# A change to a kernel

A Trainium2 kernel in Tile. Each change is traced through the code before it is run; then its result is given, and at the end why.

## The inputs

From the reference program:

~~~python
D_MODEL = 1024
BATCH = 1
SEQ = 256
DEPTH = 2
N_HEADS = 8
N_KV_HEADS = 2
HEAD_DIM = 64
Q_PER_KV = N_HEADS // N_KV_HEADS
ATTN_WIDTH = N_HEADS * HEAD_DIM
KV_WIDTH = N_KV_HEADS * HEAD_DIM
N_BRANCH = 3
CMP_LEN = 32
CMP_STRIDE = 16
CMP_HIDDEN = 128
SEL_LEN = 64
SEL_TOPK = 16
N_LOCAL_SEL = 2
WINDOW = 512
Q_BLOCK = 64
CONV_WIDTH = D_MODEL // 2
CONV_KERNEL = 31
MIX_WIDTH = ATTN_WIDTH + CONV_WIDTH
IN_WIDTH = ATTN_WIDTH + 6 * KV_WIDTH + N_HEADS * N_BRANCH + 2 * CONV_WIDTH
ROPE_THETA = 500000.0
ROPE_DIM = HEAD_DIM // 4
D_FF = 7 * D_MODEL // 2
N_EXPERTS = 8
TOP_K = 2
MOE_BLOCK = 128
EPS = 1e-6
MEM_LEN = 256
MLA_HEADS = 6
MLA_NOPE = 64
MLA_ROPE = 32
MLA_V = 64
MLA_Q_RANK = 256
MLA_KV_RANK = 128
ROPE_THETA_2 = 10000.0
DIFF_HEADS = 6
DIFF_HD = 32
MOBA_HEADS = 4
MOBA_HD = 64
MOBA_BLOCK = 256
MOBA_TOPK = 3
MOBA_Q_CHUNK = 32
Q_BLOCK_2 = 128
CROSS_HEADS = 4
CROSS_HD = D_MODEL // CROSS_HEADS
D_FF_2 = 4 * D_MODEL
NEG = -1e30
N_ALIBI = DIFF_HEADS + MOBA_HEADS
def setup_inputs(seed=0):
    out = dict(first_inputs(seed))
    for name, value in second_inputs(seed + 1).items():
        if name != "x":
            out[name + "_2"] = value
    return out
def setup_inputs(seed=0):
    import zlib
    import numpy as np
    out = dict(_drawn_inputs(seed))
    spreads = {}
    factors = {'q_norm_g': 4.873,
     'k_norm_g': 3.84,
     'cmp_pos_k': 6.464,
     'attn_norm_2': 4.487,
     'mla_q_norm_2': 8.0,
     'mla_kv_norm_2': 8.0,
     'diff_lambda_q1_2': 5.278,
     'diff_lambda_k1_2': 8.0,
     'diff_sub_norm_2': 7.083,
     'cross_norm_2': 8.0,
     'mem_norm_2': 8.0,
     'mlp_norm_2': 2.89,
     'final_norm_2': 2.845}
    for name, (base, spread) in spreads.items():
        noise = np.random.default_rng([zlib.crc32(name.encode()), seed]).standard_normal(out[name].shape)
        drawn = base * np.exp(spread * noise) if base else spread * noise
        out[name] = jnp.asarray(drawn.astype(out[name].dtype))
    for name, factor in factors.items():
        out[name] = (out[name] * factor).astype(out[name].dtype)
    return out
~~~

## The kernel

This version passes the check below. Parts that the changes do not touch are left out, as marked.

~~~python
import math
from collections import deque
from contextlib import ExitStack, nullcontext
import numpy as np
import concourse.bass as bass
import concourse.tile as tile
from concourse import mybir
from concourse._compat import with_exitstack
from concourse.masks import make_identity
import concourse._compat as _compat
def _warn_once_fixed(msg, *args, **kwargs):
    pass
# ... lines 13 to 18 left out
FT = mybir.dt.float32
FR = mybir.dt.float32r
I32 = mybir.dt.int32
AF = mybir.ActivationFunctionType
OP = mybir.AluOpType
AX = mybir.AxisListType
PSUM = bass.MemoryType.PSUM
S = 256
D = 1024
HD = 64
NCMP = 15
# ... lines 30 to 60 left out
        self.n, self.hi, self.lo, self.raw = n, hi, lo, raw
class Stream:
    RAW, SPL, LAG = 4, 5, 1
# ... lines 64 to 86 left out
    def load(self):
        while self.nd < len(self.todo) and self.live < self.RAW:
            name, c = self.todo[self.nd]
            u, w = self.spec(name)
            t = self.pool.tile([128, 2048], FT, name="raw", tag="raw", bufs=self.RAW)
# ... lines 92 to 101 left out
    def pump(self, lag=None):
# ... lines 103 to 106 left out
        while self.nu < len(self.order) and self.nu < self.nf + self.SPL - lag:
            name, i, raw = self.order[self.nu]
# ... lines 109 to 112 left out
            if raw:
# ... lines 114 to 116 left out
            src = self.chunks[key][:, (i % u) * w:(i % u + 1) * w]
            hi = self.pool.tile([128, 1024], FR, name="whi", tag="whi", bufs=self.SPL)
            lo = self.pool.tile([128, 1024], FR, name="wlo", tag="wlo", bufs=self.SPL)
            self.nc.scalar.activation(hi[:, :w], src, AF.Copy)
# ... lines 121 to 123 left out
            eng.tensor_tensor(lo[:, :w], src, hi[:, :w].bitcast(FT), op=OP.subtract)
            self.split[self.nu] = Unit(self.nu, hi, lo, None)
            self.nu += 1
            self.ended(key)
    def take(self, name, i, raw=False):
        if self.recording:
            self.order.append((name, i, raw))
            return Unit(0, Any_(), Any_(), Any_())
        assert self.order[self.nt] == (name, i, raw), (self.order[self.nt], name, i)
        self.pump(1)
        if self.nu <= self.nt:
            self.pump(0)
        assert self.nu > self.nt, (name, i)
        x = self.split.pop(self.nt)
        x.key = name, i // self.spec(name)[0]
        self.nt += 1
        return x
    def free(self, x):
        if self.recording:
            return
        assert x.n == self.nf
        self.nf += 1
        if x.raw is not None:
            self.ended(x.key)
        self.pump()
class Kernel:
    def __init__(self, ctx, tc, nc, a, order):
        self.tc, self.nc, self.a = tc, nc, a
        self.mock = order is None
        self.big = ctx.enter_context(tc.tile_pool(name="big", bufs=1))
        self.st = Stream(nc, self.big, a, order)
# ... lines 155 to 166 stand in the diff
    def fill(self, n, after):
        todo = [self.fq.popleft() for i in range(min(n, len(self.fq)))]
        with nullcontext() if self.mock else self.tc.issue_after(after.ins):
            for f in todo:
                f()
    def consts(self, ctx):
        nc, a = self.nc, self.a
        c = ctx.enter_context(self.tc.tile_pool(name="consts", bufs=1))
        self.c = c
        self.x = [c.tile([128, D], FT, name=f"x{t}") for t in range(2)]
        for t in range(2):
            nc.sync.dma_start(self.x[t], a["x"][t * 128:(t + 1) * 128])
        self.load_gain()
        self.st.pump()
        self.ident = c.tile([128, 128], FT, name="ident")
        if not self.mock:
            make_identity(nc, self.ident)
        self.mexp = c.tile([128, 24], FT, name="mexp")
        nc.vector.memset(self.mexp, -0.5)
    def consts2(self):
# ... lines 187 to 189 left out
        nc.gpsimd.affine_select(self.cm[:, 128:], self.cm[:, 128:], pattern=[[-1, 128]],
                                compare_op=OP.is_ge, fill=BIG, base=0, channel_multiplier=1)
        self.mc = c.tile([128, 2, NCMP], FT, name="mc")
        nc.gpsimd.memset(self.mc, 0.0)
        for t in range(2):
            nc.gpsimd.affine_select(self.mc[:, t], self.mc[:, t], pattern=[[-16, NCMP]],
                                    compare_op=OP.is_ge, fill=BIG, base=128 * t - 31,
# ... lines 197 to 199 left out
        nc.gpsimd.affine_select(self.rv[:, 0:1], self.rv[:, 0:1], pattern=[[0, 1]],
                                compare_op=OP.is_ge, fill=0.0, base=-31, channel_multiplier=1)
        self.before = c.tile([128, 128], FT, name="before")
        nc.gpsimd.memset(self.before, 1.0)
        nc.gpsimd.affine_select(self.before, self.before, pattern=[[1, 128]],
                                compare_op=OP.is_gt, fill=0.0, base=0, channel_multiplier=-1)
        self.ones = c.tile([128, 128], FT, name="ones")
        nc.gpsimd.memset(self.ones, 1.0)
        self.slot = c.tile([128, 128], FT, name="slot")
        nc.gpsimd.iota(self.slot, pattern=[[1, 128]], base=0, channel_multiplier=0,
                       allow_small_or_imprecise_dtypes=True)
# ... lines 211 to 216 left out
    def column(self, name, srcs):
# ... lines 218 to 220 left out
        for t, (src, n) in enumerate(srcs):
            nc.scalar.dma_start(ti[:n, t:t + 1], src)
            nc.vector.tensor_copy(tf[:n, t:t + 1], ti[:n, t:t + 1])
        return tf
    def rope_table(self, name, pos, P, half, theta):
# ... lines 226 to 261 left out
            g = self.big.tile([128, D], FT, name="gB", tag="gB", bufs=1)
# ... lines 263 to 273 left out
    def rstd(self, ss, n, inv, name="rs"):
        nc = self.nc
        ms = self.small([128, 24], name + "m")
        rs = self.small([128, 24], name)
# ... lines 278 to 282 left out
    def norm_rows(self, xt, g, ahead=None):
        nc = self.nc
        ss = self.small([128, 2], "nss")
        ms = self.small([128, 1], "nrm")
        r = self.small([128, 1], "nr")
        xn = self.big.tile([128, D], FT, name="xn", tag="xn", bufs=2)
        hs = [slice(h * 512, (h + 1) * 512) for h in range(2)]
        with self.tc.high_priority(offset=self.AHEAD if ahead is None else ahead):
# ... lines 291 to 297 left out
    def pair(self, pool, shape, name, bufs=1):
        return (pool.tile(shape, FR, name=name + "h", tag=name + "h", bufs=bufs),
                pool.tile(shape, FR, name=name + "l", tag=name + "l", bufs=bufs))
    def split(self, dst, idx, src):
        hi, lo = dst[0][idx], dst[1][idx]
        self.nc.scalar.activation(hi, src, AF.Copy)
        self.nc.vector.tensor_tensor(lo, src, hi.bitcast(FT), op=OP.subtract)
    def transposed(self, xn, hT, t, ahead=None):
        nc = self.nc
        with self.tc.high_priority(offset=self.AHEAD if ahead is None else ahead):
            for h in range(2):
                p = self.ps("tr")
# ... lines 310 to 314 left out
    def norm(self, xs, gname, tag="hT"):
        g = self.gain(gname)
        hT = self.pair(self.big, [128, 8, S], tag)
        for t in range(2):
            xn = self.norm_rows(xs[t], g)
            self.transposed(xn, hT, t)
        self.load_gain()
        return hT
    def mm3(self, out, L, R, start, stop):
        mm = self.nc.tensor.matmul
        mm(out, L[0], R[0], start=start, stop=False)
        mm(out, L[0], R[1], start=False, stop=False)
        mm(out, L[1], R[0], start=False, stop=stop)
    def ws(self, out, name, i, hT):
        u = self.st.take(name, i)
        for k in range(8):
            sl = slice(k * 128, (k + 1) * 128)
            W = (u.hi[:, sl], u.lo[:, sl])
            self.mm3(out, W, (hT[0][:, k], hT[1][:, k]), k == 0, k == 7)
        self.st.free(u)
    def wm(self, outs, name, i0, hT, n, kper, kn=8):
        for i in range(kn // kper):
            u = self.st.take(name, i0 + i)
            for kc in range(kper):
                k = i * kper + kc
                sl = slice(kc * n, (kc + 1) * n)
                for t, o in enumerate(outs):
                    tk = slice(t * 128, (t + 1) * 128)
                    self.mm3(o, (hT[0][:, k, tk], hT[1][:, k, tk]), (u.hi[:, sl], u.lo[:, sl]),
                             k == 0, k == kn - 1)
            self.st.free(u)
    def out_proj(self, name, mT):
        for h in range(2):
            o = [self.ps("acc") for t in range(2)]
            self.wm(o, name, 4 * h, mT, 512, 2)
            for t in range(2):
                xs = self.x[t][:, h * 512:(h + 1) * 512]
                self.nc.vector.tensor_tensor(xs, o[t], xs, op=OP.add)
    def rope(self, view, tab, n, half, P=128):
        nc = self.nc
        cs, sn = tab
        m1 = self.small([128, 192], "rm1", 2)
        m2 = self.small([128, 192], "rm2", 2)
        m1, m2 = (m[:P, :n * 2 * half].rearrange("p (n d) -> p n d", n=n) for m in (m1, m2))
        nc.vector.tensor_tensor(m1, view, cs[:P, None, :].to_broadcast([P, n, 2 * half]), op=OP.mult)
        nc.vector.tensor_tensor(m2[:, :, :half], view[:, :, half:], sn[:P, None, :half].to_broadcast([P, n, half]), op=OP.mult)
        nc.vector.tensor_tensor(m2[:, :, half:], view[:, :, :half], sn[:P, None, half:].to_broadcast([P, n, half]), op=OP.mult)
        nc.vector.tensor_tensor(view, m1, m2, op=OP.add)
    def mixer1(self, l):
        nc, a = self.nc, self.a
        L = str(l)
        with ExitStack() as cx:
            w = cx.enter_context(self.tc.tile_pool(name="mix" + L, bufs=1, reuse_waits="tile"))
            gt = w.tile([128, 768], FT, name="gt")
            nc.scalar.dma_start(gt, self.row("gqk" + L, 768))
            gcm = w.tile([128, 128], FT, name="gcm")
            nc.scalar.dma_start(gcm, self.row("gcm" + L, 128))
            cw = w.tile([128, 4, 31], FT, name="cw")
            nc.scalar.dma_start(cw, a["conv_w" + L])
            cv = w.tile([128, 12], FT, name="cv")
            nc.scalar.dma_start(cv, a["conv_v" + L])
            cpos = w.tile([128, 2, 16], FT, name="cpos")
            nc.scalar.dma_start(cpos, a["cmp_pos" + L])
            w2 = w.tile([128, 2, HD], FT, name="w2")
            nc.scalar.dma_start(w2, a["cmp_w2" + L])
            hT = self.norm(self.x, "an" + L)
            if l == 0:
                self.consts2()
# ... lines 383 to 413 stand in the diff
                    nc.tensor.transpose(p[:, j * 128:(j + 1) * 128], qk[:, 2 * j:2 * j + 2].rearrange("p h d -> p (h d)"), self.ident)
                nc.scalar.activation(qT[t], p.rearrange("p (j q) -> p j q", j=4), AF.Copy)
# ... lines 416 to 447 stand in the diff
            kcT = w.tile([128, NCMP], FT, name="kcT")
            vc = w.tile([128, 128], FT, name="vc")
            for kv in range(2):
                c2 = w.tile([128, 2, S], FT, name="c2", tag="t2", bufs=3)
                for g in range(2):
                    src = pc[g * HD:(g + 1) * HD, kv * S:(kv + 1) * S]
                    nc.scalar.activation(c2[:HD, g], src, AF.Copy)
                    nc.scalar.activation(c2[HD:, g, :S - 1], src[:, 1:], AF.Copy)
                B = w.tile([128, 16, 2, NCMP], FT, name="B", bufs=1)
                if self.mock:
                    src = Any_()
                else:
                    v = c2[:, :, :]
                    src = bass.AP(tensor=v.tensor, offset=v.offset, ap=[v.ap[0], [2, 16], [S, 2], [16, NCMP]])
                for g in range(2):
# ... lines 463 to 476 stand in the diff
                    nc.vector.tensor_copy(vc[:NCMP], p[:NCMP, :128])
                    continue
                sq = self.small([128, 2, HD], "csq", 1)
                nc.scalar.activation(sq[:NCMP], p[:NCMP, :128].rearrange("p (g d) -> p g d", g=2), AF.Square)
                ss = self.small([128, 2], "css", 1)
                nc.vector.tensor_reduce(ss[:NCMP], sq[:NCMP], axis=AX.X, op=OP.add)
                rs = self.rstd(ss[:NCMP], (NCMP, 2), 1.0 / HD, "cr")
                kc = self.small([128, 2, HD], "kc", 1)
                nc.vector.tensor_tensor(kc[:NCMP], p[:NCMP, :128].rearrange("p (g d) -> p g d", g=2),
# ... lines 486 to 492 stand in the diff
            mT = self.pair(self.big, [128, 8, S], "hT")
# ... lines 494 to 499 stand in the diff
                self.grain("sc", 2)
            self.conv_end(w, acc, cv, mT)
            self.wo_half("wo" + L, o, mT, 1)
            self.add(o)
    def wo_half(self, name, o, mT, part):
        for h in range(2):
            for i in range(2 * part, 2 * part + 2):
                u = self.st.take(name, 4 * part + 2 * h + i - 2 * part)
                for kc in range(2):
                    k = 2 * i + kc
                    sl = slice(kc * 512, (kc + 1) * 512)
                    for t in range(2):
                        tk = slice(t * 128, (t + 1) * 128)
                        self.mm3(o[t][h], (mT[0][:, k, tk], mT[1][:, k, tk]), (u.hi[:, sl], u.lo[:, sl]), k == 0, k == 7)
                self.st.free(u)
    def attend1(self, w, t, qT, kT, V, gates):
        nc = self.nc
        nk = 128 * (t + 1)
        gv = gates[:, t].rearrange("p (h b) -> p h b", b=3)
        po = self.ps("o")
        for g in range(2):
            nm = self.small([128, 4, 2], "nm")
# ... lines 522 to 528 stand in the diff
                for b in range(2):
                    mark = nc.vector.tensor_tensor_reduce(P[:, b, :nk], p[:, b * nk:(b + 1) * nk], self.cm[:, 256 - nk:], 1.0, 3e38,
                                                          OP.add, OP.min, nm[:, j, b:b + 1])
                self.fill(self.F1, mark)
                for b in range(2):
                    nc.scalar.activation(P[:, b, :nk], P[:, b, :nk], AF.Exp, bias=nm[:, j, b:b + 1], scale=-1.0,
                                         accum_out=sm[:, j, b:b + 1])
# ... lines 536 to 545 stand in the diff
                for kc in range(t + 1):
                    p = self.ps("tr")
                    for j in range(4):
                        nc.tensor.transpose(p[:, j * 128:(j + 1) * 128], Ps[j][:, b, kc * 128:(kc + 1) * 128], self.ident)
                    T = w.tile([128, 512], FT, name="PT", bufs=4)
                    nc.scalar.activation(T, p, AF.Copy)
                    nc.tensor.matmul(po[g * HD:(g + 1) * HD], V[:, kc, b, g * HD:(g + 1) * HD], T, start=first, stop=False)
                    first = False
        return po
    def attend_cmp(self, w, t, qT, kcT, vc, gates, po, mT):
        nc = self.nc
        sc = w.tile([128, 2, 4, NCMP], FT, name="sc", bufs=2)
        for g in range(2):
            p = self.ps("tr")
            for j in range(4):
                nc.tensor.matmul(p[:, j * 16:j * 16 + NCMP], qT[g * HD:(g + 1) * HD, j], kcT[g * HD:(g + 1) * HD], start=True, stop=True)
            nc.vector.tensor_tensor(sc[:, g], p[:, :64].rearrange("p (j n) -> p j n", j=4)[:, :, :NCMP],
                                    self.mc[:, t, None, :].to_broadcast([128, 4, NCMP]), op=OP.add)
        s8 = sc.rearrange("p g j n -> p (g j) n")
        m = self.small([128, 8], "cm8")
        nc.vector.tensor_reduce(m, s8, axis=AX.X, op=OP.min)
        nc.vector.tensor_tensor(s8, m[:, :, None].to_broadcast([128, 8, NCMP]), s8, op=OP.subtract)
        nc.scalar.activation(s8, s8, AF.Exp)
        dn = self.small([128, 8], "cd8")
        nc.vector.tensor_reduce(dn, s8, axis=AX.X, op=OP.add)
        nc.vector.tensor_scalar(dn, dn, TINY, None, op0=OP.max)
        nc.vector.reciprocal(dn, dn)
        gv = gates[:, t].rearrange("p (h b) -> p h b", b=3)
        nc.vector.scalar_tensor_tensor(dn, dn, self.rv[:, t:t + 1], gv[:, :, 0], op0=OP.mult, op1=OP.mult)
        mark = nc.vector.tensor_tensor(s8, s8, dn[:, :, None].to_broadcast([128, 8, NCMP]), op=OP.mult)
        for g in range(2):
            p = self.ps("tr")
            for j in range(4):
                nc.tensor.transpose(p[:NCMP, j * 128:(j + 1) * 128], sc[:, g, j], self.ident)
            T = w.tile([128, 512], FT, name="PTc", tag="t2", bufs=3)
            nc.scalar.activation(T[:NCMP], p[:NCMP], AF.Copy)
            nc.tensor.matmul(po[g * HD:(g + 1) * HD], vc[:NCMP, g * HD:(g + 1) * HD], T[:NCMP], start=False, stop=True)
        self.split(mT, (slice(None), slice(0, 4), slice(t * 128, (t + 1) * 128)), po.rearrange("p (j q) -> p j q", j=4))
        return mark
    def conv_end(self, w, acc, cv, mT):
        nc = self.nc
        pb = [self.ps("sc") for j in range(2)]
        pt = [pb[j // 2][:, (j % 2) * S:(j % 2 + 1) * S] for j in range(4)]
        for t in range(2):
            p = self.ps("tr")
            for j in range(4):
                nc.tensor.transpose(p[:, j * 128:(j + 1) * 128], acc[:, j, t * 128:(t + 1) * 128], self.ident)
            st = self.small([128, 6], "bst")
            nc.vector.bn_stats(st, p)
            mv = self.small([128, 2], "bmv")
            nc.vector.bn_aggr(mv, st)
            rs = self.rstd(mv[:, 1:2], (None, 1), 1.0, "lr")
            y = w.tile([128, 512], FT, name="ly", tag="t2", bufs=3)
            nc.vector.tensor_scalar(y, p, mv[:, 0:1], rs, op0=OP.subtract, op1=OP.mult)
            for j in range(4):
                nc.tensor.transpose(pt[j][:, t * 128:(t + 1) * 128], y[:, j * 128:(j + 1) * 128], self.ident)
        for j in range(4):
            y = self.small([128, S], "sg", 2)
            nc.scalar.activation(y, pt[j], AF.Silu, scale=cv[:, 4 + j:5 + j], bias=cv[:, 8 + j:9 + j])
            self.split(mT, (slice(None), 4 + j), y)
    def ffn(self, l):
        nc = self.nc
        hT = self.norm(self.x, f"fn{l}")
        self.grain("sc")
        with ExitStack() as cx:
            w = cx.enter_context(self.tc.tile_pool(name=f"ffn{l}", bufs=1, reuse_waits="tile"))
            y = [[self.ps(("acc", "o")[t]) for h in range(2)] for t in range(2)]
# ... lines 613 to 615 left out
                p = self.ps(("sc", "tr")[f % 2])
# ... lines 617 to 632 left out
    def down(self, y, name, f, A, nf):
        u = self.st.take(name, f)
        for t in range(2):
            sl = slice(t * 128, (t + 1) * 128)
# ... lines 637 to 640 left out
    def add(self, y):
# ... lines 642 to 645 left out
    def mlp(self, l):
        nc = self.nc
        hT = self.norm(self.x, f"ml{l}")
# ... lines 649 to 652 left out
            y = [[self.ps(("acc", "o")[t]) for h in range(2)] for t in range(2)]
# ... lines 654 to 656 left out
                p = self.ps(("sc", "tr")[f2 % 2])
# ... lines 658 to 675 left out
    def moe(self):
        nc = self.nc
        a = self.a
        with ExitStack() as cx:
# ... lines 680 to 683 left out
            R = self.pair(self.big, [128, 8, S], "hT")
            R = [r.rearrange("p (t k) q -> p t (k q)", t=2) for r in R]
            pl = self.ps("acc")
            for t in range(2):
                xn = self.norm_rows(self.x[t], g)
                self.split(R, (slice(None), t), xn)
                for h in range(2):
                    p = self.ps("tr")
# ... lines 692 to 737 left out
            pr = self.ps("acc")
# ... lines 739 to 751 left out
            def gather(e):
                Sx = w.tile([128, 2, 128], FR, name="S", bufs=2)
# ... lines 754 to 759 left out
                    p = self.ps("tr")
# ... lines 761 to 767 left out
                p = self.ps("tr")
                ST = w.tile([128, 2, 128], FR, name="ST", bufs=2)
# ... lines 770 to 774 left out
                sg = self.small([128, 1], "sgate", 2)
                nc.vector.tensor_copy(sg, p[:, 256:257])
                state[e] = hg, ST, sg
            def expert(e, nxt):
                hg, ST, sg = state[e]
# ... lines 780 to 782 left out
                    o = [self.ps(("sc", "acc")[i]) for i in range(2)]
# ... lines 784 to 797 left out
                    p = self.ps("tr")
# ... lines 799 to 838 left out
                        p = self.ps("tr")
# ... lines 840 to 846 left out
    def more_slots(self, w, e, R, rk, gate):
# ... lines 848 to 850 left out
        Sx = w.tile([128, 2, 128], FR, name="S", bufs=2)
# ... lines 852 to 857 left out
            p = self.ps("tr")
# ... lines 859 to 864 left out
        p = self.ps("tr")
        ST = w.tile([128, 2, 128], FT, name="STo")
# ... lines 867 to 871 left out
        sg = self.small([128, 1], "sgo", 1)
        nc.vector.tensor_copy(sg, p[:, 256:257])
        y = [self.ps("acc") for h in range(2)]
        for c in range(7):
            o = [self.ps("sc") for i in range(2)]
# ... lines 877 to 887 left out
            p = self.ps("tr")
# ... lines 889 to 892 left out
            for c2 in range(2):
                W = self.big.tile([128, 2048], FT, name="Wo", tag="eTh", bufs=1)
                nc.sync.dma_start(W, a["md"][(e * 7 + c) * 2 + c2])
                for kc in range(2):
                    k = 2 * c2 + kc
                    f = 4 * c + k
                    for h in range(2):
                        nc.tensor.matmul(y[h], A[:, k * 128:(k + 1) * 128], W[:, kc * D + h * 512:kc * D + (h + 1) * 512],
                                         start=f == 0, stop=f == 27)
        Y = w.tile([128, 2, 512], FT, name="Yo")
        for h in range(2):
            nc.scalar.activation(Y[:, h], y[h], AF.Copy, scale=sg)
        for t in range(2):
            for h in range(2):
                p = self.ps("tr")
                nc.tensor.matmul(p, ST[:, t], Y[:, h], start=True, stop=True)
                xs = self.x[t][:, h * 512:(h + 1) * 512]
                nc.vector.tensor_tensor(xs, p, xs, op=OP.add)
    def alibi(self, pool):
        nc = self.nc
        pr = self.big.tile([128, 2 * S], FT, name="posr", tag="xn", bufs=2)[:, :S]
# ... lines 914 to 916 left out
        dist = self.big.tile([128, 2, S], FT, name="dist", tag="xn", bufs=2)
# ... lines 918 to 921 left out
        for h in range(10):
            x = pool.tile([128, 384], FT, name=f"al{h}", tag=f"al{h}")
            nc.vector.scalar_tensor_tensor(x[:, :128], dist[:, 0, :128], SLOPES[h], self.cm[:, 128:], op0=OP.mult, op1=OP.add)
            nc.vector.scalar_tensor_tensor(x[:, 128:], dist[:, 1], SLOPES[h], self.cm, op0=OP.mult, op1=OP.add)
            self.tab.append((x[:, :128], x[:, 128:]))
    def softmax(self, w, p, tab, nk, i, nm, sm):
        nc = self.nc
        P = w.tile([128, S], FT, name="P", bufs=6)
        nc.vector.tensor_tensor_reduce(P[:, :nk], p[:, :nk], tab, 1.0, 3e38, OP.add, OP.min, nm[:, i:i + 1])
        nc.scalar.activation(P[:, :nk], P[:, :nk], AF.Exp, bias=nm[:, i:i + 1], scale=-1.0, accum_out=sm[:, i:i + 1])
        return P
    def mixer2(self, l, pool):
        nc, a = self.nc, self.a
        L = str(l)
        lam_init = 0.8 - 0.6 * math.exp(-0.3 * l)
        with ExitStack() as cx:
            w = cx.enter_context(self.tc.tile_pool(name="mixb" + L, bufs=1, reuse_waits="tile"))
            gq = w.tile([128, 384], FT, name="gq")
            nc.scalar.dma_start(gq, self.row("mla_g" + L, 384))
            sub = w.tile([128, 384], FT, name="sub")
            nc.scalar.dma_start(sub, self.row("sub" + L, 384))
            lm = w.tile([128, 2, 2, 32], FT, name="lm")
            nc.scalar.dma_start(lm.rearrange("p a b c -> p (a b c)"), self.row("lam" + L, 128))
            hT = self.norm(self.x, "an2" + L)
            if l == 0:
                self.alibi(pool)
            else:
                self.grain("acc")
            nc.vector.tensor_scalar(sub, sub, 1.0 - lam_init, None, op0=OP.mult)
            le = self.small([128, 2], "le", 1)
            lt = self.small([128, 32], "lt", 1)
            for i in range(2):
                nc.vector.scalar_tensor_tensor(lt, lm[:, i, 0], 1.0, lm[:, i, 1], op0=OP.mult, op1=OP.mult, accum_out=le[:, i:i + 1])
            nc.scalar.activation(le, le, AF.Exp)
            nlam = self.small([128, 1], "nlam", 1)
            nc.vector.tensor_tensor(nlam, le[:, 1:2], le[:, 0:1], op=OP.subtract)
            nc.vector.tensor_scalar(nlam, nlam, lam_init, None, op0=OP.subtract)
            if l == 0:
                self.memory(w, 1, ("dT", "V"))
            self.grain("acc", 2)
            pa = [self.ps("acc") for t in range(2)]
            self.wm([p[:, :416] for p in pa], "a" + L, 0, hT, 416, 2)
            cT = self.pair(w, [128, 3, S], "cT")
            kr = w.tile([128, 2, 32], FT, name="kr")
            for t in range(2):
                cn = w.tile([128, 384], FT, name="cn", tag="qa", bufs=1)
                ss = self.small([128, 2], "lss")
                nc.scalar.activation(cn[:, :256], pa[t][:, :256], AF.Square, accum_out=ss[:, 0:1])
                nc.scalar.activation(cn[:, 256:], pa[t][:, 256:384], AF.Square, accum_out=ss[:, 1:2])
                nc.vector.tensor_scalar(ss[:, 1:2], ss[:, 1:2], 2.0, None, op0=OP.mult)
                rs = self.rstd(ss, (None, 2), 1.0 / 256, "lr2")
                nc.vector.scalar_tensor_tensor(cn[:, :256], pa[t][:, :256], rs[:, 0:1], gq[:, :256], op0=OP.mult, op1=OP.mult)
                nc.vector.scalar_tensor_tensor(cn[:, 256:], pa[t][:, 256:384], rs[:, 1:2], gq[:, 256:], op0=OP.mult, op1=OP.mult)
                nc.vector.tensor_copy(kr[:, t], pa[t][:, 384:416])
                p = self.ps("tr")
                for k in range(3):
                    nc.tensor.transpose(p[:, k * 128:(k + 1) * 128], cn[:, k * 128:(k + 1) * 128], self.ident)
                self.split(cT, (slice(None), slice(None), slice(t * 128, (t + 1) * 128)), p[:, :384].rearrange("p (k q) -> p k q", k=3))
                self.rope(kr[:, t:t + 1], self.rope2[t], 1, 16)
            dT = w.tile([128, 10, S], FT, name="dT")
            for i in range(5):
                p = self.ps("acc")
                self.ws(p[:, :S], "d" + L, 2 * i, hT)
                self.ws(p[:, S:], "d" + L, 2 * i + 1, hT)
                for h in range(2):
                    b = 2 * i + h
                    sc = -(32 ** -0.5) if b < 3 else -(HD ** -0.5) if 6 <= b < 8 else 1.0
                    nc.scalar.activation(dT[:, b], p[:, h * S:(h + 1) * S], AF.Copy, scale=sc)
            V = w.tile([128, 2, 640], FT, name="V")
            pv = [self.ps("acc") for t in range(2)]
            self.wm([p[:, :384] for p in pv], "dv" + L, 0, hT, 384, 2)
            for t in range(2):
                nc.scalar.activation(V[:, t, :384], pv[t][:, :384], AF.Copy)
            pv = self.ps("acc")
            pw = self.ps("acc")
            self.wm([pv[:, :256], pw[:, :256]], "mv" + L, 0, hT, 256, 4)
            for t, p in enumerate((pv, pw)):
                nc.vector.tensor_copy(V[:, t, 384:], p[:, :256])
# ... lines 1000 to 1002 left out
            pq = [[self.ps(("acc", "o")[t]) for h in range(2)] for t in range(2)]
            for h in range(2):
                u = self.st.take("uq" + L, h)
                for k in range(2):
                    sl = slice(k * 288, (k + 1) * 288)
                    for t in range(2):
                        tk = slice(t * 128, (t + 1) * 128)
                        self.mm3(pq[t][h][:, :288], (cT[0][:, k, tk], cT[1][:, k, tk]), (u.hi[:, sl], u.lo[:, sl]), k == 0, k == 1)
                self.st.free(u)
            for t in range(2):
                qa = w.tile([128, 6, 96], FT, name="qa", bufs=1)
                for h in range(2):
                    nc.scalar.activation(qa[:, 3 * h:3 * h + 3], pq[t][h][:, :288].rearrange("p (h d) -> p h d", d=96), AF.Copy, scale=-(96 ** -0.5))
                self.rope(qa[:, :, 64:], self.rope2[t], 6, 16)
                self.heads_T(qa, qaT, t)
            pk = [[self.ps(("acc", "o")[t]) for h in range(2)] for t in range(2)]
            u = self.st.take("ukv" + L, 0)
            for h in range(2):
                sl = slice(h * 384, (h + 1) * 384)
                for t in range(2):
                    tk = slice(t * 128, (t + 1) * 128)
                    self.mm3(pk[t][h][:, :384], (cT[0][:, 2, tk], cT[1][:, 2, tk]), (u.hi[:, sl], u.lo[:, sl]), True, True)
            self.st.free(u)
# ... lines 1026 to 1040 left out
            p = self.ps("tr")
# ... lines 1042 to 1048 left out
    def attend2(self, w, t, dT, V, qaT, kaT, va, nlam, sub, mT):
        nc = self.nc
        nk = 128 * (t + 1)
        tk = slice(t * 128, (t + 1) * 128)
        def transposed(P):
            p = self.ps("tr")
# ... lines 1055 to 1061 left out
        for g0 in range(0, 10, 2):
            nm = self.small([128, 2], "nm2")
            sm = self.small([128, 2], "sm2")
            Ps = []
            for i, (kind, h) in enumerate(jobs[g0:g0 + 2]):
                p = self.ps("sc")
# ... lines 1068 to 1086 left out
        for h in range(6):
            nm = self.small([128, 2], "nm2")
            sm = self.small([128, 2], "sm2")
            Ps = []
            for i in range(2):
                r = slice((h % 2) * 64 + i * 32, (h % 2) * 64 + i * 32 + 32)
                p = self.ps("sc")
                nc.tensor.matmul(p[:, :nk], dT[r, h // 2, tk], dT[r, 3 + h // 2, :nk], start=True, stop=True)
                Ps.append(self.softmax(w, p, self.tab[h][t], nk, i, nm, sm))
            nc.vector.reciprocal(sm, sm)
            nc.vector.tensor_tensor(sm[:, 1:2], sm[:, 1:2], nlam, op=OP.mult)
            nc.vector.tensor_scalar(Ps[1][:, :nk], Ps[1][:, :nk], sm[:, 1:2], None, op0=OP.mult)
            nc.vector.scalar_tensor_tensor(Ps[0][:, :nk], Ps[0][:, :nk], sm[:, 0:1], Ps[1][:, :nk], op0=OP.mult, op1=OP.add)
            T = transposed(Ps[0])
            for kc in range(t + 1):
                nc.tensor.matmul(po[:, h * 64:(h + 1) * 64], T[:, kc * 128:(kc + 1) * 128], V[:, kc, h * 64:(h + 1) * 64], start=kc == 0, stop=kc == t)
        o = w.tile([128, 6, 64], FT, name="od", tag="qa", bufs=1)
        nc.scalar.activation(o.rearrange("p h d -> p (h d)"), po[:, :384], AF.Square)
        ss = self.small([128, 6], "dss")
        nc.vector.tensor_reduce(ss, o, axis=AX.X, op=OP.add)
        rs = self.rstd(ss, (None, 6), 1.0 / 64, "dr")
        nc.vector.tensor_tensor(o, po[:, :384].rearrange("p (h d) -> p h d", d=64), rs[:, :, None].to_broadcast([128, 6, 64]), op=OP.mult)
        of = o.rearrange("p h d -> p (h d)")
        nc.vector.tensor_tensor(of, of, sub, op=OP.mult)
        p = self.ps("tr")
        for k in range(3):
            nc.tensor.transpose(p[:, k * 128:(k + 1) * 128], of[:, k * 128:(k + 1) * 128], self.ident)
        self.split(mT, (slice(None), slice(3, 6), tk), p[:, :384].rearrange("p (k q) -> p k q", k=3))
    def cross(self, l):
        nc, a = self.nc, self.a
        L = str(l)
        with ExitStack() as cx:
            w = cx.enter_context(self.tc.tile_pool(name="cross" + L, bufs=1, reuse_waits="tile"))
            hT = self.norm(self.x, "cr" + L)
            self.grain("sc")
            kT = w.tile([128, 8, S], FT, name="kT")
            nc.sync.dma_start(kT, self.mk[l])
            V = w.tile([128, 2, D], FT, name="V")
            nc.sync.dma_start(V, self.mv[l])
            qT = w.tile([128, 8, S], FT, name="qT")
            for i in range(4):
                p = self.ps("acc")
                self.ws(p[:, :S], "xq" + L, 2 * i, hT)
                self.ws(p[:, S:], "xq" + L, 2 * i + 1, hT)
                nc.scalar.activation(qT[:, 2 * i:2 * i + 2], p.rearrange("p (b q) -> p b q", b=2), AF.Copy, scale=-1.0 / 16)
            mT = self.pair(self.big, [128, 8, S], "hT")
            PT = [w.tile([128, 2, S], FT, name="PT", bufs=4) for h in range(4)]
            for t in range(2):
                tk = slice(t * 128, (t + 1) * 128)
                for h in range(4):
                    p = self.ps("sc")
                    for k in range(2):
                        nc.tensor.matmul(p[:, :S], qT[:, 2 * h + k, tk], kT[:, 2 * h + k], start=k == 0, stop=k == 1)
                    nm = self.small([128, 1], "xnm")
                    sm = self.small([128, 1], "xsm")
                    nc.vector.tensor_reduce(nm, p[:, :S], axis=AX.X, op=OP.min)
                    P = w.tile([128, S], FT, name="P", bufs=3)
                    nc.scalar.activation(P, p[:, :S], AF.Exp, bias=nm, scale=-1.0, accum_out=sm)
                    nc.vector.reciprocal(sm, sm)
                    nc.vector.tensor_scalar(P, P, sm, None, op0=OP.mult)
                    p = self.ps("tr")
                    for m in range(2):
                        nc.tensor.transpose(p[:, m * 128:(m + 1) * 128], P[:, m * 128:(m + 1) * 128], self.ident)
                    nc.vector.tensor_copy(PT[h][:, :, tk], p[:, :S].rearrange("p (m q) -> p m q", m=2))
            for h in range(4):
                p = self.ps("sc")
                for c in range(2):
                    for m in range(2):
                        nc.tensor.matmul(p[:, c * S:(c + 1) * S], V[:, m, h * 256 + c * 128:h * 256 + (c + 1) * 128], PT[h][:, m],
                                         start=m == 0, stop=m == 1)
                self.split(mT, (slice(None), slice(2 * h, 2 * h + 2)), p.rearrange("p (c q) -> p c q", c=2))
# ... lines 1158 to 1168 stand in the diff
    def grain(self, tag, n=1):
        nc, eT = self.nc, self.eT
        for _ in range(n):
            l, i = self.grains.popleft()
            L = str(l)
            p = self.ps(tag)
            if i < 4:
                self.ws(p[:, :S], "xk" + L, 2 * i, eT)
                self.ws(p[:, S:], "xk" + L, 2 * i + 1, eT)
                dst = self.mk[l][:, 2 * i:2 * i + 2]
            else:
                c = i - 4
                us = [self.st.take("xv" + L, 2 * c + i) for i in range(2)]
                for t in range(2):
                    tk = slice(t * 128, (t + 1) * 128)
                    for k in range(8):
                        u, sl = us[k // 4], slice(k % 4 * S, (k % 4 + 1) * S)
                        self.mm3(p[:, t * S:(t + 1) * S], (eT[0][:, k, tk], eT[1][:, k, tk]), (u.hi[:, sl], u.lo[:, sl]), k == 0, k == 7)
                for u in us:
                    self.st.free(u)
                dst = self.mv[l][:, :, c * S:(c + 1) * S]
            o = self.big.tile([128, 2, S], FT, name="mo", tag="mo", bufs=1)
            nc.scalar.activation(o, p.rearrange("p (b q) -> p b q", b=2), AF.Copy)
            nc.scalar.dma_start(dst, o)
    def run(self, ctx):
        nc = self.nc
        dr = ctx.enter_context(self.tc.tile_pool(name="scratch", bufs=1, space=bass.MemoryType.DRAM))
        self.mk = [dr.tile([128, 8, S], FT, name=f"mk{l}") for l in range(2)]
        self.mv = [dr.tile([128, 2, D], FT, name=f"mv{l}") for l in range(2)]
# ... lines 1198 to 1202 left out
        with ExitStack() as cx:
# ... lines 1204 to 1209 left out
            for t in range(2):
                xn = self.norm_rows(self.x[t], g)
                nc.sync.dma_start(self.a["out"][t * 128:(t + 1) * 128], xn)
# ... lines 1213 to 1216 left out
def order_of_weights():
    k = Kernel(Any_(), Any_(), Any_(), Any_(), None)
    k.run(Any_())
    return k.st.order
# ... lines 1221 to 1242 left out
        L = str(l)
# ... lines 1244 to 1316 left out
~~~

## The check

Each version is built for the chip and then run in the instruction-level simulator with its race detector on. The run must end, and the outputs must be finite and agree with the reference within bounds. A version can fail by a data race, a semaphore race, a deadlock, NaN or inf, wrong values, a read of memory that it has not written, or a refusal by the build. The simulator fills memory that was never written with NaN and refuses most reads of bytes that still belong to an earlier tile. Tile gives a tile its slot at its first write; tiles of one tag take their slots in the order in which the code first writes them, while other ready work may be reordered; a deadlock over slots is found when the kernel is built.

## Change 1, to the kernel above

~~~diff
--- before.py
+++ after.py
@@ -155,12 +155,16 @@
         self.psp = ctx.enter_context(tc.tile_pool(name="psum", bufs=8, space=PSUM))
         self.sm = ctx.enter_context(tc.tile_pool(name="small", bufs=4))
         self.fq = deque()
+        self.trs = deque(["t0", "t1"])
         self.gains = deque(["an0", "fn0", "an1", "fn1", "an20", "cr0", "ml0", "an21", "cr1", "ml1", "fin"])
         self.gload = deque()
     AHEAD = 100
     F0, F1, F2 = 30, 2, 4
-    PS = {"acc": 2, "o": 2, "sc": 2, "tr": 2}
+    PS = {"acc": 2, "o": 2, "sc": 2, "t0": 1, "t1": 1}
     def ps(self, tag):
+        if tag == "tr":
+            tag = self.trs[0]
+            self.trs.rotate(-1)
         return self.psp.tile([128, 512], FT, name=tag, tag=tag, bufs=self.PS[tag])
     def small(self, shape, name, bufs=3):
         return self.sm.tile(shape, FT, name=name, tag=name, bufs=bufs)
@@ -383,31 +387,51 @@
             else:
                 self.grain("acc")
             nc.vector.tensor_scalar(gt[:, :512], gt[:, :512], -0.125, None, op0=OP.mult)
+            hp = w.tile([128, 4, 30 + S], FT, name="hp")
+            acc = w.tile([128, 4, S], FT, name="acc")
+            nc.gpsimd.memset(hp[:, :, :30], 0.0)
+            def conv_in(j):
+                p = self.ps("acc")
+                self.ws(p[:, :S], "u" + L, 2 * j, hT)
+                self.ws(p[:, S:], "u" + L, 2 * j + 1, hT)
+                sg = self.small([128, S], "sg", 2)
+                nc.scalar.activation(sg, p[:, S:], AF.Sigmoid)
+                return nc.vector.tensor_tensor(hp[:, j, 30:], p[:, :S], sg, op=OP.mult)
+            def tap(j, k):
+                if k == 0:
+                    nc.vector.tensor_scalar(acc[:, j], hp[:, j, k:k + S], cw[:, j, k:k + 1], cv[:, j:j + 1], op0=OP.mult, op1=OP.add)
+                else:
+                    nc.vector.scalar_tensor_tensor(acc[:, j], hp[:, j, k:k + S], cw[:, j, k:k + 1], acc[:, j], op0=OP.mult, op1=OP.add)
+            for j in range(2):
+                mark = conv_in(j)
+            for jj in (0, 2):
+                for k in range(31):
+                    for j in (jj, jj + 1):
+                        self.fq.append(lambda j=j, k=k: tap(j, k))
+            self.fill(self.F0, mark)
             pa = [self.ps("sc") for t in range(2)]
             self.wm(pa, "q" + L, 0, hT, 512, 2)
             pb = [self.ps("o") for t in range(2)]
             self.wm(pb, "kv" + L, 0, hT, 512, 2)
-            if l == 0:
-                self.memory(w, 0, ("acc", "hp"))
             qT = [w.tile([128, 4, 128], FT, name=f"qT{t}") for t in range(2)]
             kT = w.tile([128, 2, S], FT, name="kT")
             V = w.tile([128, 2, 2, 128], FT, name="V")
             for t in range(2):
                 qk = w.tile([128, 12, HD], FT, name="qk", bufs=2)
-                sq = qk.rearrange("p h d -> p (h d)")
-                nc.scalar.activation(sq[:, :512], pa[t], AF.Square)
-                nc.scalar.activation(sq[:, 512:], pb[t][:, :256], AF.Square)
+                qf = qk.rearrange("p h d -> p (h d)")
+                sq = w.tile([128, 12, HD], FT, name="sq", tag="P", bufs=6)
+                sf = sq.rearrange("p h d -> p (h d)")
+                nc.scalar.activation(sf[:, :512], pa[t], AF.Square)
+                nc.scalar.activation(sf[:, 512:], pb[t][:, :256], AF.Square)
                 nc.scalar.activation(V[:, t], pb[t][:, 256:].rearrange("p (b d) -> p b d", b=2), AF.Copy)
                 ss = self.small([128, 12], "qss")
-                nc.vector.tensor_reduce(ss, sq.rearrange("p (h d) -> p h d", d=HD), axis=AX.X, op=OP.add)
+                nc.vector.tensor_reduce(ss, sq, axis=AX.X, op=OP.add)
                 rs = self.rstd(ss, (None, 12), 1.0 / HD, "qr")
                 nc.vector.tensor_tensor(qk[:, :8].rearrange("p (j g) d -> p g j d", g=2),
                                         pa[t].rearrange("p (g j d) -> p g j d", g=2, j=4),
-                                        rs[:, :8].rearrange("p (g j) -> p g j", g=2)[:, :, :, None].to_broadcast([128, 2, 4, HD]),
-                                        op=OP.mult)
-                nc.vector.tensor_tensor(qk[:, 8:], pb[t][:, :256].rearrange("p (h d) -> p h d", d=HD),
-                                        rs[:, 8:12, None].to_broadcast([128, 4, HD]), op=OP.mult)
-                nc.vector.tensor_tensor(qk.rearrange("p h d -> p (h d)"), qk.rearrange("p h d -> p (h d)"), gt, op=OP.mult)
+                                        gt[:, :512].rearrange("p (g j d) -> p g j d", g=2, j=4), op=OP.mult)
+                nc.vector.tensor_tensor(qf[:, 512:], pb[t][:, :256], gt[:, 512:], op=OP.mult)
+                nc.vector.tensor_tensor(qk, qk, rs[:, :, None].to_broadcast([128, 12, HD]), op=OP.mult)
                 self.rope(qk[:, :, :16], self.rope1[t], 12, 8)
                 p = self.ps("tr")
                 for j in range(4):
@@ -416,32 +440,25 @@
                 p = self.ps("tr")
                 for b in range(2):
                     nc.tensor.transpose(p[:, b * 128:(b + 1) * 128], qk[:, 8 + 2 * b:10 + 2 * b].rearrange("p h d -> p (h d)"), self.ident)
-                nc.vector.tensor_copy(kT[:, :, t * 128:(t + 1) * 128], p[:, :256].rearrange("p (b q) -> p b q", b=2))
-            hp = w.tile([128, 4, 30 + S], FT, name="hp")
-            nc.gpsimd.memset(hp[:, :, :30], 0.0)
-            for j in range(4):
-                p = self.ps("acc")
-                self.ws(p[:, :S], "u" + L, 2 * j, hT)
-                self.ws(p[:, S:], "u" + L, 2 * j + 1, hT)
-                sg = self.small([128, S], "sg", 2)
-                nc.scalar.activation(sg, p[:, S:], AF.Sigmoid)
-                mark = nc.vector.tensor_tensor(hp[:, j, 30:], p[:, :S], sg, op=OP.mult)
-            acc = w.tile([128, 4, S], FT, name="acc")
-            def tap(j, k):
-                if k == 0:
-                    nc.vector.tensor_scalar(acc[:, j], hp[:, j, k:k + S], cw[:, j, k:k + 1], cv[:, j:j + 1], op0=OP.mult, op1=OP.add)
-                else:
-                    nc.vector.scalar_tensor_tensor(acc[:, j], hp[:, j, k:k + S], cw[:, j, k:k + 1], acc[:, j], op0=OP.mult, op1=OP.add)
-            for jj in (0, 2):
-                for k in range(31):
-                    for j in (jj, jj + 1):
-                        self.fq.append(lambda j=j, k=k: tap(j, k))
-            self.fill(self.F0, mark)
-            pg = [self.ps("acc") for t in range(2)]
-            self.wm([p[:, :24] for p in pg], "gt" + L, 0, hT, 24, 8)
+                nc.scalar.activation(kT[:, :, t * 128:(t + 1) * 128], p[:, :256].rearrange("p (b q) -> p b q", b=2), AF.Copy)
+            if l == 0:
+                self.memory(w, 0, ("acc", "hp"))
+            for j in range(2, 4):
+                mark = conv_in(j)
+            self.trs = deque(["t0", "acc"])
+            u = self.st.take("gt" + L, 0)
+            p = self.ps("t1")
+            for k in range(8):
+                sl = slice(k * 24, (k + 1) * 24)
+                self.mm3(p[:24, :S], (u.hi[:, sl], u.lo[:, sl]), (hT[0][:, k], hT[1][:, k]), k == 0, k == 7)
+            self.st.free(u)
+            gs = w.tile([128, S], FT, name="gs", tag="t2", bufs=3)
+            nc.scalar.activation(gs[:24], p[:24, :S], AF.Sigmoid)
+            p = self.ps("t1")
             gates = w.tile([128, 2, 24], FT, name="gates")
             for t in range(2):
-                nc.scalar.activation(gates[:, t], pg[t][:, :24], AF.Sigmoid)
+                nc.tensor.transpose(p[:, t * 24:(t + 1) * 24], gs[:24, t * 128:(t + 1) * 128], self.ident[:24, :24])
+            nc.scalar.activation(gates, p[:, :48].rearrange("p (t g) -> p t g", t=2), AF.Copy)
             pc = self.ps("acc")
             self.ws(pc[:, :S], "c" + L, 0, hT)
             self.ws(pc[:, S:], "c" + L, 1, hT)
@@ -463,14 +480,18 @@
                     nc.vector.tensor_tensor(B[:, :, g], src[:, :, g],
                                             cpos[:, kv, :, None].to_broadcast([128, 16, NCMP]), op=OP.add)
                 u = self.st.take(("w1k" if kv == 0 else "w1v") + L, 0, raw=True)
-                p = self.ps("tr")
+                p = self.ps("t1")
                 for i in range(16):
-                    nc.tensor.matmul(p[:, :30], u.raw[:, i * 128:(i + 1) * 128], B[:, i].rearrange("p g n -> p (g n)"),
+                    nc.tensor.matmul(p[:30, :128], B[:, i].rearrange("p g n -> p (g n)"), u.raw[:, i * 128:(i + 1) * 128],
                                      start=i == 0, stop=i == 15)
                 self.st.free(u)
+                hr = w.tile([128, 128], FT, name="hr")
+                nc.scalar.activation(hr[:30], p[:30, :128], AF.Gelu_apprx_tanh)
+                p = self.ps("t1")
+                nc.tensor.transpose(p[:, :30], hr[:30], self.ident[:30, :30])
                 hid = w.tile([128, 30], FT, name="hid", bufs=2)
-                nc.scalar.activation(hid, p[:, :30], AF.Gelu_apprx_tanh)
-                p = self.ps("tr")
+                nc.scalar.activation(hid, p[:, :30], AF.Copy)
+                p = self.ps("t1")
                 for g in range(2):
                     nc.tensor.matmul(p[:NCMP, g * HD:(g + 1) * HD], hid[:, g * NCMP:(g + 1) * NCMP], w2[:, kv], start=True, stop=True)
                 if kv:
@@ -486,7 +507,7 @@
                                         rs[:, :, None].to_broadcast([NCMP, 2, HD]), op=OP.mult)
                 nc.vector.tensor_tensor(kc[:NCMP].rearrange("p g d -> p (g d)"), kc[:NCMP].rearrange("p g d -> p (g d)"), gcm[:NCMP], op=OP.mult)
                 self.rope(kc[:NCMP, :, :16], self.ropec, 2, 8, NCMP)
-                p = self.ps("tr")
+                p = self.ps("t1")
                 nc.tensor.transpose(p[:, :NCMP], kc[:NCMP].rearrange("p g d -> p (g d)"), self.ident[:NCMP, :NCMP])
                 nc.vector.tensor_copy(kcT, p[:, :NCMP])
             po = [self.attend1(w, t, qT[t], kT, V, gates) for t in range(2)]
@@ -494,6 +515,7 @@
             for t in range(2):
                 mark = self.attend_cmp(w, t, qT[t], kcT, vc, gates, po[t], mT)
             self.fill(200, mark)
+            self.trs = deque(["t0", "t1"])
             o = [[self.ps(("acc", "o")[t]) for h in range(2)] for t in range(2)]
             self.wo_half("wo" + L, o, mT, 0)
             if l == 0:
@@ -522,7 +544,7 @@
             sm = self.small([128, 4, 2], "smx")
             Ps = []
             for j in range(4):
-                p = self.ps(("sc", "acc")[j % 2])
+                p = self.ps("sc")
                 nc.tensor.matmul(p[:, :2 * nk].rearrange("p (b k) -> p b k", b=2), qT[g * HD:(g + 1) * HD, j],
                                  kT[g * HD:(g + 1) * HD, :, :nk], start=True, stop=True)
                 P = w.tile([128, 2, S], FT, name="P", bufs=6)
@@ -536,10 +558,10 @@
                 Ps.append(P)
             nc.vector.tensor_scalar(sm, sm, TINY, None, op0=OP.max)
             nc.vector.reciprocal(sm, sm)
-            nc.vector.tensor_tensor(sm, sm, gv[:, 4 * g:4 * g + 4, 1:3], op=OP.mult)
+            mark = nc.vector.tensor_tensor(sm, sm, gv[:, 4 * g:4 * g + 4, 1:3], op=OP.mult)
             for j in range(4):
                 for b in range(2):
-                    mark = nc.vector.tensor_scalar(Ps[j][:, b, :nk], Ps[j][:, b, :nk], sm[:, j, b:b + 1], None, op0=OP.mult)
+                    nc.scalar.activation(Ps[j][:, b, :nk], Ps[j][:, b, :nk], AF.Copy, scale=sm[:, j, b:b + 1])
             self.fill(self.F2, mark)
             first = True
             for b in range(2):
@@ -1158,11 +1180,11 @@
             self.out_proj("xo" + L, mT)
     def memory(self, w, l, tags):
         nc = self.nc
-        g = w.tile([128, D], FT, name="gm", tag=tags[0])
+        g = w.tile([128, D], FT, name="gm", tag=tags[0], bufs=2 if tags[0] == tags[1] else 1)
         nc.scalar.dma_start(g, self.row("me" + str(l), D))
         self.eT = self.pair(self.big, [128, 8, S], "eT")
         for t in range(2):
-            m = w.tile([128, D], FT, name="mem", tag=tags[1])
+            m = w.tile([128, D], FT, name="mem", tag=tags[1], bufs=2 if tags[0] == tags[1] else 1)
             nc.scalar.dma_start(m, self.a["mem"][t * 128:(t + 1) * 128])
             self.transposed(self.norm_rows(m, g, 0), self.eT, t, 0)
         self.grains = deque([(l, i) for i in range(8)])
~~~

### Trace

**Step 1. Hunks in order.**
- `__init__`/`ps`: the PSUM tag "tr" (2 banks) becomes "t0" and "t1" (1 each). "tr" now names the head of a rotating deque.
- `mixer1` front: `hp`, `acc`, `conv_in(0..1)`, the tap queue and `fill(self.F0, mark)` move ahead of the q/kv products. `self.memory(w, 0, ("acc", "hp"))` moves behind the q/k loop.
- q/k loop: squares go into `sq` (tag "P"). The gain is applied first and `rs` last. The kT copy moves to ScalarE.
- Gates: computed transposed in "t1", with `gs` in tag "t2". `trs` becomes t0/acc.
- Compression: the matmul operands swap and `hr` is transposed back, through "t1".
- `trs` is reset before the output projection.
- `attend1`: scores use "sc" only. The probability scaling moves to ScalarE, and `mark` becomes the `sm` product.
- `memory`: `bufs=2` if the two tags are equal, otherwise 1.

**Step 2. PSUM budget.** 2+2+2+1+1 = 8 banks, and PSUM has 8 banks. The deque has two entries at all times, so `self.PS[tag]` finds t0, t1 or acc. While `trs` holds "acc", `pc` occupies one of the two acc banks until the c2 copies finish. `attend1` comes after that, so one bank remains even beforehand. After the reset, `o` takes both acc banks and both "o" banks, and `conv_end` draws "tr" from t0/t1. No shortage appears here.

**Step 3. Who owns tags "acc" and "hp" in pool `w`?** The pool has `bufs=1`. In layer 0 the code now writes, in order:
- `nc.gpsimd.memset(hp[:, :, :30], 0.0)`: the first write of `hp`, which takes the only "hp" slot.
- `conv_in(0)` and `conv_in(1)`: hp[:,0,30:] and hp[:,1,30:].
- `self.fill(self.F0, mark)`: 30 closures are popped. These are k=0..14 for j=0 and j=1. `tap(0,0)` writes `acc[:, 0]`, the first write of `acc`, which takes the only "acc" slot.

Queue length is 2·31·2 = 124, so 94 taps remain. They include k=15..30 for j=0,1 and all 62 for j=2,3.

**Step 4. What does `memory` ask for?** The tags differ, so both tiles get `bufs` 1. `g = w.tile([128, D], ..., tag="acc")` is first written by `nc.scalar.dma_start(g, ...)`. `m` under tag "hp" is first written by `nc.scalar.dma_start(m, ...)`, for t=0 and t=1. Sizes fit: `acc` is 4·256 = 1024 floats and `hp` is 4·286 = 1144. Each is therefore the second tile of a one-slot tag and needs the first tile's release.

**Step 5. When are `acc` and `hp` released?** A release depends on every accessor. For `hp`, accessors later in the code are `conv_in(2)`, `conv_in(3)` and the 94 taps, which are emitted by the fills in `attend1` and by `self.fill(200, mark)`. For `acc` they are those taps and `conv_end`, where `nc.tensor.transpose(p[...], acc[:, j, ...], self.ident)` reads it for t=0 and t=1.

**Step 6. Can the scheduler simply run those accessors first and `memory` afterwards?** `memory` calls `self.transposed(...)`, which takes `self.ps("tr")` for h=0,1 and t=0,1: four tiles, two on t0 and two on t1, each tag one bank. These are first written before any later t0/t1 tile. Later ones include the gates' `p = self.ps("t1")` and `conv_end`'s `p = self.ps("tr")`, which the reset deque draws from t0/t1. So `conv_end` cannot write its transposes of `acc` until `memory`'s transposes have had their banks. Those transposes need `norm_rows(m, g, 0)`, hence the DMAs into `gm` and `mem`, hence the release of `acc` and `hp`. The cycle is: gm load, `acc` release, `conv_end` transposes, t0/t1 slot, `memory` transposes, gm load.

**Step 7. Is there a second edge?** The gates wait for "t1". In `attend1`, `sm` needs `gates`, and `self.fill(self.F2, mark)` queues taps behind that product. Hence some of the remaining `hp` readers also stand behind `memory`. The `mem` load waits for them, closing a cycle on `hp` too. Layer 1 never calls `memory`, but layer 0 always does. The old order escaped this: `memory` came before the first writes of `hp` and `acc`, so gm and mem were the first holders and were finished with early.

**Step 8. Normalisation order in the q/k loop.** `pa` has heads in (g j) order: `pa[t].rearrange("p (g j d) -> p g j d", g=2, j=4)`. `sf[:, :512]` squares it unpermuted, so `ss[h]` and `rs[h]` use h = 4g+j. `qk` is stored (j g), slot 2j+g. The new last product, `nc.vector.tensor_tensor(qk, qk, rs[:, :, None]...)`, gives slot s the factor `rs[s]`. Slot 0 is head 0, correct. Slot 1 (j=0, g=1) holds head 4 but gets head 1's factor. Slot 6 (j=3, g=0) holds head 3 but gets head 6's. Slot 7 is right. The removed lines permuted `rs` by (g j). Six query heads are therefore scaled by another head's norm, which gives finite wrong values if the kernel runs. The k slots 8..11 match.

The gain read, `gt[:, :512]` viewed (g j d), is also re-ordered. It is harmless if the row repeats one 64-wide vector; its contents are left out.

**Step 9. Remaining places.**
- Gates: lhsT is [128,24] and rhs [128,256], so the output is p[:24,:256]. The transposes of gs[:24] with ident[:24,:24] give 128x24 at columns 0..23 and 24..47, all written before the 48-column copy.
- Compression: B[:, i] is [128,30] against raw [128,128], so p[:30,:128]. `hr[:30]` is written before its transpose. `hid` is a full [128,30].
- ScalarE with a [128,1] scale pointer is legal per the Trainium skill's ScalarE page, which lets scale be a per-partition pointer.
- `sq` at 768 floats widens the six "P" slots by 1 KiB each, 6 KiB in all. The total cannot be formed from the printed lines.

**Step 10. Forecast.** Two faults stand. Step 8's wrong scale would need a run to show. Steps 4 to 7 form a slot cycle that holds on every schedule and is found while the kernel is being built, so it comes first. The version is expected to fail at build with a deadlock over the "acc" and "hp" slots.

Verdict before the run: it deadlocks (chance of passing: 3 in 100).

### Result

The version deadlocked.

~~~text
DeadlockException: Deadlock detected!
Tile mem_737 (needed by I-738, InstDMACopy from kernel.py::1188) is waiting for a slot of tag 'hp' of pool 'mix0' (bufs=1); all of that tag's slots are held by hp_372.
Tile gB_1920 (needed by I-1921, InstDMACopy from kernel.py::267) is waiting for a slot of tag 'gB' (without tag= or offset=, a tile's tag is its name) of pool 'big' (bufs=1); all of that tag's slots are held by gB_179.
Tile gm_733 (needed by I-734, InstDMACopy from kernel.py::1184) is waiting for a slot of tag 'acc' of pool 'mix0' (bufs=1); all of that tag's slots are held by acc_373.
Tile whi_1561 (needed by I-1563, InstActivation from kernel.py::120) is waiting for a slot of tag 'whi' (without tag= or offset=, a tile's tag is its name) of pool 'big' (bufs=5); all of that tag's slots are held by whi_1029, whi_1089, whi_814, whi_966, whi_994.
Tile raw_1087 (needed by I-1088, InstDMACopy from kernel.py::92) is waiting for a slot of tag 'raw' (without tag= or offset=, a tile's tag is its name) of pool 'big' (bufs=4); all of that tag's slots are held by raw_1027, raw_633, raw_667, raw_998.
Tile sc_1247 (needed by I-1248, InstMatmult from kernel.py::548) is waiting for a slot of tag 'sc' (without tag= or offset=, a tile's tag is its name) of pool 'psum' (bufs=2); all of that tag's slots are held by sc_1195, sc_1204.
Tile P_1197 (needed by I-1198, InstCustomDveAnt from kernel.py::552) is waiting for a slot of tag 'P' (without tag= or offset=, a tile's tag is its name) of pool 'mix0' (bufs=6); all of that tag's slots are held by P_1110, P_1119, P_1128, P_1137, P_1179, P_1188.
If the tiles on a line above must be live at the same time, raise bufs= for their tag or give some of them another tag.
  line 1335, in kernel: with tile.TileContext(nc, schedule_with_timeline_sim=True) as tc:
~~~

## Trying a fix

Steps 4 to 7 found it: gm_733 waits for acc_373 and mem_737 for hp_372. The later `memory` needs a tag already finished with; "qk" has two slots, matching the added equal-tags `bufs=2`. Step 8's rs order, and likely-equal gain order, are mended too.

~~~diff
--- before.py
+++ after.py
@@ -430,7 +430,11 @@
                 nc.vector.tensor_tensor(qk[:, :8].rearrange("p (j g) d -> p g j d", g=2),
                                         pa[t].rearrange("p (g j d) -> p g j d", g=2, j=4),
-                                        gt[:, :512].rearrange("p (g j d) -> p g j d", g=2, j=4), op=OP.mult)
+                                        gt[:, :512].rearrange("p (j g d) -> p g j d", g=2, j=4), op=OP.mult)
                 nc.vector.tensor_tensor(qf[:, 512:], pb[t][:, :256], gt[:, 512:], op=OP.mult)
-                nc.vector.tensor_tensor(qk, qk, rs[:, :, None].to_broadcast([128, 12, HD]), op=OP.mult)
+                qv = qk[:, :8].rearrange("p (j g) d -> p g j d", g=2)
+                nc.vector.tensor_tensor(qv, qv,
+                                        rs[:, :8].rearrange("p (g j) -> p g j", g=2)[:, :, :, None].to_broadcast([128, 2, 4, HD]),
+                                        op=OP.mult)
+                nc.vector.tensor_tensor(qk[:, 8:], qk[:, 8:], rs[:, 8:12, None].to_broadcast([128, 4, HD]), op=OP.mult)
                 self.rope(qk[:, :, :16], self.rope1[t], 12, 8)
                 p = self.ps("tr")
@@ -443,5 +447,5 @@
                 nc.scalar.activation(kT[:, :, t * 128:(t + 1) * 128], p[:, :256].rearrange("p (b q) -> p b q", b=2), AF.Copy)
             if l == 0:
-                self.memory(w, 0, ("acc", "hp"))
+                self.memory(w, 0, ("qk", "qk"))
             for j in range(2, 4):
                 mark = conv_in(j)
~~~

Both `qk` tiles have their last readers before `memory`, so `gm` and the first `mem` get slots, and the second `mem` follows the first one's norm. No tap stands in that chain. Each slot grows from 768 to 1024 floats, 2 KiB in all, on top of the 6 KiB of "P"; the SBUF total is not printed and is the main risk. The split product restores each head's own factor. Chance of passing: 82 in 100.

The patched version passed the check.

The run confirms that the "qk" slots close no cycle and that the build's space and the values pass; the patched version was not run on a chip. The patch cures the fault for the check. It gives up loading `gm` and the first `mem` before the `qk` tiles' last readers. Calling `memory` before the `hp` memset is another place, which was not tried. The reordering of `gt` rests on a left-out row; neither it nor the split product was tested alone.

## Why change 1 failed

The rule comes from the stated check: tiles of one tag are first written in code order. `memory` therefore takes its t0 and t1 banks ahead of the gates and of `conv_end`, and the release of `hp` and that of `acc` each wait for accessors that stand behind one of these. Before the change, `memory` ran ahead of the first writes of `hp` and `acc`, which protected it.

The second rule concerns values: a factor computed in one head order must be permuted with the data that it scales. The removed lines read `rs[:, :8]` by (g j), which kept each head with its own norm.

On a chip. The build stops while the instructions are being ordered, so no program exists and nothing reaches a chip.

The trace in hindsight. Steps 3 to 7 decided it.

Recounted: 2·31·2 = 124 taps, 30 filled, 94 left (32 + 62). `acc` is 1024 floats, `hp` 1144. The fills in `attend1` take 4·(4·2+4) = 48, so 46 wait for `self.fill(200, mark)`.

The result settles the waits on both tags. It prints no wait for t0 or t1, so that link is recounted from the code. The held P tiles fit it, since they wait for the gates' product and for a "tr" bank alike.

Step 8's second fault is real in the code, though it was never run: slots 1 to 6 get another head's factor. The patched version passes with the factor permuted again. Step 8's remark on `gt` rests on left-out lines, and the pass does not test it, because the patched version reads `gt` in slot order. The space total that step 9 declined to form proved no obstacle, even with 2 KiB more for "qk".

To carry over. When a change moves a tile's first write ahead of a temporary that borrows its tag, and the tag has no other slot free, list the tile's remaining accessors and check that none waits for the temporary, whether through data, through an added ordering or through another tag's write order.
